# A change to a kernel

A Trainium2 kernel in Tile. Each change is traced through the code before it is run; then its result is given, and at the end why.

## The inputs

From the reference program:

~~~python
D_MODEL = 1024
BATCH = 1
SEQ = 256
DEPTH = 1
N_MIXERS = 2
MLSTM_HEADS = 4
MLSTM_DK = 128
MLSTM_DV = D_MODEL // MLSTM_HEADS
MLSTM_CHUNK = 128
QK_WIDTH = MLSTM_HEADS * MLSTM_DK
V_WIDTH = MLSTM_HEADS * MLSTM_DV
N_GATE_COLS = 4 * MLSTM_HEADS
MLSTM_IN_WIDTH = 2 * QK_WIDTH + 2 * V_WIDTH + N_GATE_COLS
FORGET_BIAS = 3.0
POOL_WINDOWS = (2, 4, 8, 16)
POOL_GROUPS = len(POOL_WINDOWS)
POOL_GROUP_WIDTH = D_MODEL // POOL_GROUPS
D_FF = 4 * D_MODEL
PLE_DIM = 256
N_MLSTM_LAYERS = (DEPTH + N_MIXERS - 1) // N_MIXERS
N_POOL_LAYERS = DEPTH // N_MIXERS
EPS = 1e-6
CHUNK = 64
Q_BLOCK = 128
FOX_HEADS = 8
FOX_HEAD_DIM = 64
FOX_WIDTH = FOX_HEADS * FOX_HEAD_DIM
RWKV_HEADS = 8
RWKV_HEAD_DIM = 64
RWKV_WIDTH = RWKV_HEADS * RWKV_HEAD_DIM
W_LORA = 64
A_LORA = 64
G_LORA = 128
GN_EPS = 64e-5
PEER_HEADS = 8
PEER_N_KEYS = 128
PEER_N_EXPERTS = PEER_N_KEYS * PEER_N_KEYS
PEER_HALF = 128
PEER_TOPK = 16
PEER_TOKEN_BLOCK = 128
DN_ALPHA = (2 * DEPTH) ** 0.25
LN_EPS = 1e-5
def setup_inputs(seed=0):
    out = dict(first_inputs(seed))
    for name, value in second_inputs(seed + 1).items():
        if name != "x":
            out[name + "_2"] = value
    return out
def setup_inputs(seed=0):
    import zlib
    import numpy as np
    out = dict(_drawn_inputs(seed))
    spreads = {}
    factors = {'norm_ple': 5.877,
     'ple_gate_b': 26.945,
     'fox_f_bias_2': 38.144,
     'rwkv_w2_2': 8.0,
     'rwkv_k_k_2': 37.732,
     'rwkv_k_a_2': 3.901,
     'rwkv_ln_g_2': 4.872,
     'rwkv_ln_b_2': 33.527,
     'ln1_b_2': 3.963,
     'ln2_b_2': 5.682}
    for name, (base, spread) in spreads.items():
        noise = np.random.default_rng([zlib.crc32(name.encode()), seed]).standard_normal(out[name].shape)
        drawn = base * np.exp(spread * noise) if base else spread * noise
        out[name] = __import__('jax').numpy.asarray(drawn.astype(out[name].dtype))
    for name, factor in factors.items():
        out[name] = (out[name] * factor).astype(out[name].dtype)
    return out
~~~

## The kernel

This version passes the check below. Parts that the changes do not touch are left out, as marked.

~~~python
import math
from contextlib import ExitStack
from itertools import chain
import concourse.bass as bass
import concourse.tile as tile
from concourse import mybir
from concourse._compat import with_exitstack
F = mybir.dt.float32
R = mybir.dt.float32r
BF = mybir.dt.bfloat16
I32 = mybir.dt.int32
U32 = mybir.dt.uint32
AF = mybir.ActivationFunctionType
OP = mybir.AluOpType
PSUM = bass.MemoryType.PSUM
S, D = 256, 1024
# ... lines 17 to 19 left out
def block_kernel(ctx: ExitStack, tc: tile.TileContext, I, out):
    nc = tc.nc
    V, A, T, G = nc.vector, nc.scalar, nc.tensor, nc.gpsimd
    fixed = ctx.enter_context(tc.tile_pool(name="fixed", bufs=1))
    xap = ctx.enter_context(tc.tile_pool(name="xap", bufs=1))
    wst, xts = ExitStack(), ExitStack()
    const = wst.enter_context(tc.tile_pool(name="const", bufs=1, side="right"))
    sm = wst.enter_context(tc.tile_pool(name="sm", bufs=4, side="right"))
    wraw = wst.enter_context(tc.tile_pool(name="wraw", bufs=4, side="right"))
    WF = 1056
    rings = [(wst.enter_context(tc.tile_pool(name="wsp", bufs=3, side="right")), WF)]
# ... lines 31 to 53 left out
    def cmp_const(nm, src, val, op, pool=const):
        t = pool.tile([128, 128], F, name=nm)
        V.tensor_scalar(t, src, float(val), None, op0=op)
        return t
    ident = fixed.tile([128, 128], F, name="ident")
    G.tensor_scalar(ident, jp, 0.0, None, op0=OP.is_equal)
# ... lines 60 to 63 left out
    for nm, n in (("norm_mlp", 8), ("norm_ple", 8), ("norm_final", 8),
                  ("mlstm_head_norm", 8), ("rwkv_mu_2", 14), ("rwkv_a0_2", 4),
                  ("rwkv_k_k_2", 4), ("rwkv_k_a_2", 4), ("rwkv_r_k_2", 4)):
# ... lines 67 to 74 left out
    def row_const(nm, src1d, n, pool=const, **kw):
        t = pool.tile([128, n], F, name=nm, **kw)
        G.dma_start(out=t, in_=bcast(src1d, n))
        return t
    man0 = ExitStack()
    man0.enter_context(tc.manual_schedule(engines=MAN | {mybir.EngineType.Activation}))
# ... lines 81 to 84 left out
        for _ in range(n):
# ... lines 86 to 103 left out
        V.tensor_scalar(t, v.bitcast(I32), 1, None, op0=OP.logical_shift_right)
# ... lines 105 to 129 left out
    def to_T(h, tbs, gain, tag="xt", nk=8, pool=xtp, cs=None, lazy=False, bank=pb):
        x1 = pool.tile([128, nk, S], R, tag=tag + "1", name=tag + "1")
        x2 = pool.tile([128, nk, S], R, tag=tag + "2", name=tag + "2")
# ... lines 133 to 162 left out
    def wload(W, k0, kn, pieces, eng=None, tags=("w1", "w2")):
# ... lines 164 to 167 left out
        w1, w2 = (ring.tile([128, width], R, tag=w, name="w") for w in tags)
# ... lines 169 to 174 left out
        A.activation(out=w1[:, :kn * cn], in_=raw[:, :kn * cn], func=AF.Copy)
# ... lines 176 to 179 left out
        T.matmul(o, lhsT=a1, rhs=b1, start=start, stop=False)
        T.matmul(o, lhsT=a1, rhs=b2, start=False, stop=False)
        T.matmul(o, lhsT=a2, rhs=b1, start=False, stop=stop)
    def gemm(W, pieces, xt, jobs, nk=8, pair=None, order=None):
        x1, x2 = xt
# ... lines 185 to 191 left out
        for n, k0 in enumerate(order):
            kn = min(kc, nk - k0)
            w1, w2 = wload(W, k0, kn, pieces)
            if pair is not None and n + 1 < len(order):
                pair(order[n + 1])
            for kk in range(kn):
                k = k0 + kk
                for n, (o, bank, t, a, b) in enumerate(jobs):
                    st = k == order[0] and first[bank] == n
# ... lines 201 to 240 left out
        A.activation(out=e, in_=ab, func=AF.Exp, scale=-1.0)
        l = sm.tile([128, n, m], F, tag="ls2", name="ls2", bufs=1)
        A.activation(out=l, in_=e, func=AF.Ln, bias=1.0)
        o = sm.tile([128, n, m], F, tag="ls3", name="ls3", bufs=1)
        V.scalar_tensor_tensor(o, src, 0.0, l, op0=OP.min, op1=OP.subtract)
# ... lines 246 to 249 left out
    mp = mx.enter_context(tc.tile_pool(name="mlstm", bufs=1))
    mw = mx.enter_context(tc.tile_pool(name="mlstm_w", bufs=2))
    gTp = pb()
    ops = [pa(), pa()]
    x1, x2, pair = to_T(x0, (0, 1), "norm_mix", lazy=True)
    xt = x1, x2
# ... lines 256 to 262 left out
    man0.close()
    rbc = row_bc(rstd, "rbc")
    vec_ps = pb()
    T.transpose(vec_ps[:, :128], vecs_raw, ident)
    V.tensor_copy(vecs, vec_ps[:, :128])
    gT = mp.tile([16, S], F, name="gT")
    A.activation(out=gT, in_=gTp[:16, :S], func=AF.Copy)
    gps = pb()
    for t in range(2):
        T.transpose(gps[:, t * 16:(t + 1) * 16], gT[:, t * 128:(t + 1) * 128], ident[:16, :16])
# ... lines 273 to 283 left out
    so = mp.tile([128, 2, D], F, name="so")
    for t in range(2):
        A.activation(out=so[:, t, 512:1024], in_=ops[t], func=AF.Sigmoid, scale=rstd[:, t:t + 1])
# ... lines 287 to 312 left out
    for t in range(2):
        o = grp[:8, t * 128:(t + 1) * 128]
        T.matmul(o, lhsT=gp[:, t, 0], rhs=ident, start=True, stop=False)
        T.matmul(o, lhsT=gp[:, 1 - t, 1], rhs=anti, start=False, stop=True)
# ... lines 317 to 327 left out
    for t in range(2):
        T.matmul(mps[:, t * 8:(t + 1) * 8], lhsT=mr[:, 128 + t * 128:256 + t * 128], rhs=ident[:8, :8],
# ... lines 330 to 338 left out
    A.activation(out=em, in_=em, func=AF.Exp, scale=-1.0)
# ... lines 340 to 346 left out
    for h in range(H):
# ... lines 348 to 351 left out
        for d in range(2):
            mb = pb()
            for t in range(2):
                col = mt[:, t, h:h + 1] if d == 0 else mt[:, 1 - t, 4 + h:5 + h]
                T.matmul(mb[:, t * 128:(t + 1) * 128], lhsT=col.to_broadcast([128, 128]),
                         rhs=ident if d == 0 else anti, start=True, stop=True)
# ... lines 358 to 366 left out
            A.activation(out=e, in_=e, func=AF.Exp, scale=-1.0)
            p = mp.tile([128, 384], F, name=f"pt{h}_{d}")
# ... lines 369 to 381 left out
    for c in range(2):
        ps = tok_gemm(w_in, 1024 + c * 512, xt)
        for t in range(2):
            A.activation(out=vt[:, t, 2 * c:2 * c + 2, 0:256], in_=ps[t].rearrange("p (h v) -> p h v", h=2),
                         func=AF.Copy, scale=rstd[:, t:t + 1])
    hh = mp.tile([128, 2, D], F, name="hh")
    hs = mp.tile([128, 8], F, name="hs")
    hv = mp.tile([128, 8], F, name="hv")
    def heads(t, h0):
        for h in (h0, h0 + 1):
# ... lines 392 to 403 left out
            A.activation(out=o, in_=nps[0][:, 0:256], func=AF.Copy, scale=rd[:, 0:1])
            V.scalar_tensor_tensor(o, nps[1][:, 0:256], rd[:, 1:2], o, op0=OP.mult, op1=OP.add)
            junk = jkp.tile([128, D], BF, tag="junk", name="junk")
            c = h // 2 * 4 + t * 2 + h % 2
            A.activation(out=junk[:, :256], in_=o, func=AF.Square, accum_out=hs[:, c:c + 1])
# ... lines 409 to 427 left out
    for t in range(2):
        A.activation(out=so[:, t, 0:512], in_=ps[t], func=AF.Sigmoid, scale=rstd[:, t:t + 1])
# ... lines 430 to 432 left out
    h1 = res.tile([128, 2, D], F, tag="h", name="h1")
    x1, x2, pair = to_T(h1, (0, 1), "norm_mlp", lazy=True, bank=pa)
    xt = x1, x2
    for c in range(2):
        ps = tok_gemm(I["mlstm_w_out"][0], c * 512, ht, order=(4, 6, 0, 2),
# ... lines 438 to 442 left out
    mx.close()
    rstd = rms_stats(h1)
    r2 = sm.tile([128, 2], F, tag="r2", name="r2", bufs=1)
    V.tensor_tensor(r2, rstd, rstd, op=OP.mult)
    with tc.tile_pool(name="mlp", bufs=2) as lp:
        acc = [[pa() for c in range(2)] for t in range(2)]
        def hidden(n0):
            p4 = feat_gemm(I["mlp_w1"][0], ((n0 * 128, 512),), xt, pb)
            s1 = lp.tile([128, 4, S], R, tag="s1", name="s1")
            s2 = lp.tile([128, 4, S], R, tag="s2", name="s2")
            for q in range(2):
# ... lines 454 to 458 left out
                o2 = s2[:, q * 2:q * 2 + 2].rearrange("p a b -> p (a b)")
                A.activation(out=o1, in_=sq, func=AF.Copy)
                V.tensor_tensor(o2, sq, o1.bitcast(F), op=OP.subtract)
            return s1, s2
# ... lines 463 to 488 left out
        T.transpose(ps[:, :128], l0, ident)
# ... lines 490 to 501 left out
        V.tensor_scalar(dec, dec, dmid, None, op0=OP.subtract)
        for n0 in range(0, 32, 4):
            s1, s2 = nxt
            if n0 < 28:
                nxt = hidden(n0 + 4)
            for k in range(4):
                w1, w2 = wload(I["mlp_w2"][0], n0 + k, 1, ((0, D),))
                for t in range(2):
                    ts = slice(t * 128, (t + 1) * 128)
                    for c in range(2):
                        cs = slice(c * 512, (c + 1) * 512)
                        mm3(acc[t][c], (s1[:, k, ts], s2[:, k, ts]), (w1[:, 0, cs], w2[:, 0, cs]),
                            n0 + k == 0, n0 + k == 31)
        h2 = res.tile([128, 2, D], F, tag="h", name="h2")
        for t in range(2):
            for c in range(2):
                V.scalar_tensor_tensor(h2[:, t, c * 512:(c + 1) * 512], acc[t][c], r2[:, t:t + 1],
                                       h1[:, t, c * 512:(c + 1) * 512], op0=OP.mult, op1=OP.add)
    ALPHA = 2.0 ** 0.25
    nf_bc = row_const("nf_bc", I["norm_final"], D, res, tag="row")
    xa = xap.tile([128, 2, D], F, name="xa")
    plx = ExitStack()
    lp = plx.enter_context(tc.tile_pool(name="ple", bufs=1))
    pr = lp.tile([128, 2, 256], F, name="pr")
    nc.sync.dma_start(out=pr, in_=row_major(I["p"][0, 0]))
    p1, p2 = to_T(pr, (0, 1), None, tag="pt", nk=2, pool=lp)
    pw = lp.tile([128, 2, D], F, name="pw")
    for c in range(2):
        ps = tok_gemm(I["ple_w"][0], c * 512, (p1, p2), nk=2, bank=pb)
        for t in range(2):
            A.activation(out=pw[:, t, c * 512:(c + 1) * 512], in_=ps[t], func=AF.Copy)
    xt = to_T(h2, (0, 1), "norm_ple", bank=pa)
    rstd = rms_stats(h2)
    fvx, wszx = ExitStack(), ExitStack()
    fv = fvx.enter_context(tc.tile_pool(name="fox_v", bufs=1, side="right"))
    vF = fv.tile([128, 2, 512], F, name="vF")
    rings[:] = rings * 3 + [(wszx.enter_context(tc.tile_pool(name="wsz", bufs=2, side="right")), D)] * 2
    turn[0] = 0
    h3 = res.tile([128, 2, D], F, tag="h", name="h3")
    Wg = I["ple_gate_w"][0]
    nfs = lp.tile([128, D], F, name="nfs")
    A.activation(out=nfs, in_=nf_bc, func=AF.Copy, scale=ALPHA * math.sqrt(D))
    ss = sm.tile([128, 2, 2], F, tag="ss4", name="ss4")
    def gated(t, c, ps):
# ... lines 546 to 549 left out
        A.activation(out=z, in_=z, func=AF.Sigmoid)
# ... lines 551 to 553 left out
        junk = jkp.tile([128, D], BF, tag="junk", name="junk")
        A.activation(out=junk[:, :512], in_=h3[:, t, cs], func=AF.Square, accum_out=ss[:, t, c:c + 1])
        yield
    def normed(t, ps):
        yield from gated(t, 1, ps)
        v = sm.tile([128, 1], F, tag="lnv", name="lnv")
        V.scalar_tensor_tensor(v, ss[:, t, 0:1], D * 1e-6, ss[:, t, 1:2], op0=OP.add, op1=OP.add)
# ... lines 561 to 566 left out
    for t, ps in enumerate(tok_gemm(Wg, 0, xt)):
        for _ in gated(t, 0, ps):
            pass
    man0 = ExitStack()
    man0.enter_context(tc.manual_schedule(engines=MAN))
    values_w, norms = [], []
    def norm_next(t, n=1):
        for _ in range(n):
            next(norms[t], None)
    def chained(t, ps):
        norms.append(normed(t, ps))
        if t == 0:
            values_w.append(wload(I["w_in_2"][0], 0, 2, ((1024, 512),)))
# ... lines 580 to 584 left out
    W2 = I["w_in_2"][0]
    x1, x2, pair = to_T(xa, (0, 1), None, cs=1.0 / ALPHA, lazy=True)
    xt = x1, x2
# ... lines 588 to 590 left out
    def values_load(m):
        if m:
            values_w.append(wload(W2, 2 * m, 2, ((1024, 512),), G if m < 3 else V))
        return values_w[m]
    def values(t, ps):
        A.activation(out=vF[:, t], in_=ps, func=AF.Copy)
# ... lines 597 to 601 left out
    man0.close()
    wszx.close()
    rings[:] = rings[:1]
    plx.close()
    b1.close()
    mid = ExitStack()
    m2 = mid.enter_context(tc.tile_pool(name="mid", bufs=1))
    yf1 = m2.tile([128, 4, S], R, name="yf1")
    yf2 = m2.tile([128, 4, S], R, name="yf2")
    yr = [[m2.tile([128, 4, 128], R, name=f"yr{t}{i}") for i in range(2)] for t in range(2)]
    sgp = mid.enter_context(tc.tile_pool(name="sgp", bufs=1))
    mixp = ExitStack()
    rp = mixp.enter_context(tc.tile_pool(name="rwkv", bufs=1))
    rwx = ExitStack()
    rw = rwx.enter_context(tc.tile_pool(name="rwkv_f", bufs=1))
    RB = 1544
    lo_raw = rw.tile([128, 512], F, name="lo_raw")
    A.dma_start(out=lo_raw[0:64], in_=I["rwkv_w2_2"][0])
    A.dma_start(out=lo_raw[64:128], in_=I["rwkv_a2_2"][0])
    g2 = rp.tile([128, 512], F, name="g2")
    A.dma_start(out=g2, in_=I["rwkv_g2_2"][0])
    w0_bc = rw.tile([128, 512], F, tag="vT", name="w0_bc")
    A.dma_start(out=w0_bc, in_=bcast(I["rwkv_w0_2"][0], 512))
    lng = rp.tile([128, 512], F, name="lng")
    A.dma_start(out=lng, in_=bcast(I["rwkv_ln_g_2"][0], 512))
    lnb = rp.tile([128, 512], F, name="lnb")
    A.dma_start(out=lnb, in_=bcast(I["rwkv_ln_b_2"][0], 512))
# ... lines 629 to 633 left out
    A.dma_start(out=fb, in_=I["fox_f_bias_2"][0].rearrange("(p o) -> p o", o=1))
    def shifted(dst, c0):
# ... lines 636 to 644 left out
        for b in range(n):
            f = c0 // 128 + b
            ps = bps[b // 2][:, (b % 2) * S:(b % 2 + 1) * S]
            A.activation(out=dst[:, b], in_=ps, func=AF.Copy, scale=omu[:, f:f + 1])
# ... lines 649 to 655 left out
    A.activation(out=tw, in_=lor[0:64, 0], func=AF.Tanh)
    sgl = rp.tile([128, S], F, name="sgl")
    A.activation(out=sgl, in_=lor[:, 1], func=AF.Sigmoid)
# ... lines 659 to 661 left out
        T.matmul(ps, lhsT=tw[:, t * 128:(t + 1) * 128], rhs=lo_raw[0:64], start=True, stop=True)
        V.tensor_tensor(sw[:, t], ps, w0_bc, op=OP.add)
    A.activation(out=sw, in_=sw, func=AF.Sigmoid)
# ... lines 665 to 668 left out
        A.activation(out=aT[:, f], in_=ps[:, :S], func=AF.Sigmoid, bias=vec("rwkv_a0_2", f))
    kn = rp.tile([128, 4, S], F, name="kn")
    for f in range(4):
        A.activation(out=kn[:, f], in_=kT_[:, f], func=AF.Square, scale=vec("rwkv_k_k_2", f))
# ... lines 673 to 681 left out
    for b in range(2):
        ps = pb()
        for j in range(2):
            f = 2 * b + j
            for t in range(2):
                T.transpose(ps[:, j * S + t * 128:j * S + (t + 1) * 128], rn[:, t, f], ident)
# ... lines 688 to 701 left out
    for f in range(4):
# ... lines 703 to 709 left out
        A.activation(out=Pe, in_=p3, func=AF.Exp)
        A.activation(out=Pi, in_=p3, func=AF.Exp, scale=-1.0)
# ... lines 712 to 714 left out
        V.tensor_tensor(b_, b_, a_, op=OP.mult)
        V.tensor_tensor(c2(b_), c2(b_), Pi[:, :, 1:129], op=OP.mult)
        V.tensor_scalar(a_, a_, -1.0, vec("rwkv_k_a_2", f), op0=OP.add, op1=OP.mult)
        V.scalar_tensor_tensor(a_, a_, 1.0, k_, op0=OP.add, op1=OP.mult)
# ... lines 719 to 725 left out
        for i, src in enumerate((vT[:, f, 0:128], vT[:, f, 128:256], b_[:, 0:128], k_[:, 0:128])):
            T.transpose(ps[:, i * 128:(i + 1) * 128], src, ident)
        fs = slice(f * 128, (f + 1) * 128)
        p4 = ps.rearrange("p (i t) -> p i t", i=4)
        A.activation(out=vtok[:, :, fs], in_=p4[:, 0:2], func=AF.Copy)
        A.activation(out=bktok[:, :, fs], in_=p4[:, 2:4], func=AF.Copy)
    bon = rp.tile([128, 2, 8], F, name="bon")
    V.tensor_copy(bon, bps[:, :16].rearrange("p (t h) -> p t h", t=2))
    foxp = ExitStack()
    fp = foxp.enter_context(tc.tile_pool(name="fox", bufs=1))
    fw = foxp.enter_context(tc.tile_pool(name="fox_w", bufs=2))
    qF = fp.tile([128, 4, S], F, name="qF")
    kF = fp.tile([128, 4, S], F, name="kF")
    for dst, c0 in ((qF, 0), (kF, 512)):
        for b, ps in enumerate(feat_gemm(W2, ((c0, 512),), xt)):
            A.activation(out=dst[:, 2 * b:2 * b + 2], in_=ps.rearrange("p (k t) -> p k t", k=2), func=AF.Copy)
    ps = pb()
    for t in range(2):
        T.transpose(ps[:, t * 8:(t + 1) * 8], fT[:, t * 128:(t + 1) * 128], ident[:8, :8])
# ... lines 745 to 765 left out
    for i in range(3):
        V.tensor_copy(sel[32 * i:32 * i + 8], ident[32 * i:32 * i + 8, 32 * i:32 * i + 8])
    idb = fp.tile([128, 128], BF, name="idb")
    V.tensor_copy(idb, ident)
    negb = fp.tile([128, 128], BF, name="negb")
    V.tensor_scalar(negb, jp, 0.0, -BIG, op0=OP.is_gt, op1=OP.mult)
    for f in range(4):
        yps = pb()
        for h in (2 * f, 2 * f + 1):
# ... lines 775 to 781 left out
            nm = fw.tile([128, 2], F, tag="nm", name="nm")
            su = fw.tile([128, 2], F, tag="su", name="su")
            P = fw.tile([128, 384], F, tag="P", name="P")
            V.tensor_reduce(out=nm[:, 0:1], in_=sc[:, 0:128], op=OP.max, axis=mybir.AxisListType.X)
            V.tensor_reduce(out=nm[:, 1:2], in_=sc[:, 128:384], op=OP.max, axis=mybir.AxisListType.X)
            V.tensor_scalar(nm, nm, -0.125, None, op0=OP.mult)
            for t, o0, n in ((0, 0, 128), (1, 128, 256)):
                A.activation(out=P[:, o0:o0 + n], in_=sc[:, o0:o0 + n], func=AF.Exp, scale=0.125,
                             bias=nm[:, t:t + 1], accum_out=su[:, t:t + 1])
# ... lines 791 to 794 left out
            for j in range(3):
                T.transpose(tp[:, j * 128:(j + 1) * 128], P[:, j * 128:(j + 1) * 128], ident)
            pT = fw.tile([128, 384], F, tag="pT", name="pT")
            A.activation(out=pT, in_=tp[:, :384], func=AF.Copy)
# ... lines 799 to 802 left out
        A.activation(out=yf1[:, f], in_=yps[:, :S], func=AF.Copy)
        V.tensor_tensor(yf2[:, f], yps[:, :S], yf1[:, f].bitcast(F), op=OP.subtract)
    foxp.close()
    fvx.close()
    rwx.close()
    rl_ = mixp.enter_context(tc.tile_pool(name="rwkv_l", bufs=2))
# ... lines 809 to 812 left out
    def build(g):
        MM, Y = {}, {}
        MMs[g], Ys[g] = MM, Y
        for c in range(2):
            ts = slice(c * 128, (c + 1) * 128)
            Y[c] = rl_.tile([128, 4, 128], F, tag="Y", name="Y", bufs=4)
            for h in range(4):
# ... lines 820 to 827 left out
                V.tensor_tensor(Y[c][:, h], Y[c][:, h], ident, op=OP.add)
                MM[c, h] = m
                yield
    def inverse(g):
        MM, Y, X = MMs[g], Ys[g], {}
        for b in range(1, 7):
            for c in range(2):
                px = pb()
                for h in range(4):
                    T.transpose(px[:, h * 128:(h + 1) * 128], Y[c][:, h], ident)
                X[c] = rl_.tile([128, 4, 128], F, tag="X", name="X")
                A.activation(out=X[c], in_=q4(px), func=AF.Copy)
# ... lines 840 to 853 left out
    def recur(g, c, pa):
# ... lines 855 to 866 left out
        A.activation(out=Z, in_=zp[:, :256], func=AF.Copy)
# ... lines 868 to 871 left out
        A.activation(out=SA, in_=sp[:, :256], func=AF.Copy)
# ... lines 873 to 895 left out
    def finish(g, c, yp, pa):
# ... lines 897 to 901 left out
        st = sm.tile([128, 4, 6], F, tag="gst", name="gst")
        ag = sm.tile([128, 4, 2], F, tag="gag", name="gag")
        for h in range(4):
            V.bn_stats(out=st[:, h], in_=yp[:, cols(h)])
        for h in range(4):
            V.bn_aggr(out=ag[:, h], in_=st[:, h:h + 1])
# ... lines 908 to 914 left out
        V.tensor_tensor(h4(yt), h4(yt), bc(rsqrt(va, 4)), op=OP.mult)
        V.tensor_tensor(yt, yt, vb_, op=OP.add)
# ... lines 917 to 920 left out
        for j in range(2):
            T.transpose(ps[:, j * 128:(j + 1) * 128], yt[:, j * 128:(j + 1) * 128], ident)
        p3 = ps[:, :256].rearrange("p (k t) -> p k t", k=2)
        ks = slice(2 * g, 2 * g + 2)
        A.activation(out=yr[c][0][:, ks], in_=p3, func=AF.Copy)
        V.tensor_tensor(yr[c][1][:, ks], p3, yr[c][0][:, ks].bitcast(F), op=OP.subtract)
    sg = sgp.tile([128, 2, 2, D], F, name="sg")
# ... lines 928 to 931 left out
    xts.close()
    rings.append((wst.enter_context(tc.tile_pool(name="wsx", bufs=3, side="right")), D))
    def pieces(W, c0, nk):
        return [wload(W, k0, 2, ((c0, 512),)) for k0 in range(0, nk, 2)]
    def tile_gemm(ws, x12, order):
        o = pa()
        for k in order:
            w1, w2 = ws[k // 2]
            mm3(o, (x12[0][:, k], x12[1][:, k]), (w1[:, k % 2], w2[:, k % 2]), k == order[0], k == order[-1])
        return o
    for _ in build(0):
        pass
    more1 = build(1)
    for n, _ in enumerate(inverse(0)):
        if n >= 2 and n % 2 == 0:
            next(more1, None)
    for _ in more1:
        pass
    for n, _ in enumerate(inverse(1)):
# ... lines 951 to 956 left out
    for c in range(2):
        cs = slice(c * 512, (c + 1) * 512)
        ps = tok_gemm(I["p_fox_2"][0], c * 512, (yf1, yf2), nk=4)
        for t in range(2):
            V.tensor_tensor(sg[:, t, 0, cs], ps[t], sg[:, t, 0, cs], op=OP.mult)
    wp = [pieces(I["p_rwkv_2"][0], c * 512, 4) for c in range(2)]
    mixp.close()
    rings[:] = [rings[(turn[0] + i) % 2] for i in range(2)]
    rings.append((wst.enter_context(tc.tile_pool(name="wsy", bufs=2, side="right")), D))
    rings0 = list(rings)
    rings[:] = [rings[i] for i in (0, 1, 2, 0, 2)]
    turn[0] = 0
    stp_ = wst.enter_context(tc.tile_pool(name="stage", bufs=4, side="right"))
    lnp = wst.enter_context(tc.tile_pool(name="ln1", bufs=1, side="right"))
    ln = {}
    for nm in ("ln1_g_2", "ln1_b_2"):
        ln[nm] = row_const(nm, I[nm][0], D, lnp)
    def half_T(src, c):
        ps = pb()
        for k in range(4):
            T.transpose(ps[:, k * 128:(k + 1) * 128], src[:, (4 * c + k) * 128:(4 * c + k + 1) * 128], ident)
        return ps.rearrange("p (k t) -> p k t", k=4)
    wo = [pieces(I["w_o_2"][0], 0, 8)]
    mT = []
    for t in range(2):
        h1_, h2_ = [stp_.tile([128, 8, 128], R, tag="st", name=f"st{i}") for i in range(2)]
        mT.append((h1_, h2_))
        for c in range(2):
# ... lines 985 to 989 left out
            p3 = half_T(sg[:, t, 0], c)
            A.activation(out=h1_[:, ks], in_=p3, func=AF.Copy)
            V.tensor_tensor(h2_[:, ks], p3, h1_[:, ks].bitcast(F), op=OP.subtract)
    mid.close()
    rcx.close()
    pe_ = ctx.enter_context(tc.tile_pool(name="peer", bufs=1))
    late = ExitStack()
    ub = ctx.enter_context(tc.tile_pool(name="ub", bufs=6))
    tk = late.enter_context(tc.tile_pool(name="topk", bufs=1))
    wo.append([wload(I["w_o_2"][0], 0, 2, ((512, 512),))])
    rings[:] = [(ub, D)]
    wo[1] += [wload(I["w_o_2"][0], k0, 2, ((512, 512),), tags=("u", "u")) for k0 in (2, 4, 6)]
    qx = ExitStack()
    qp = qx.enter_context(tc.tile_pool(name="query", bufs=1))
    xF = stp_.tile([128, 8, S], F, name="xF", bufs=1)
    MMS = (*range(2, 48, 3), *range(50, 124, 4))
    utab, vtab = I["peer_u_2"][0], I["peer_v_2"][0]
    vhalf = vtab.rearrange("e (a d) -> (e a) d", a=2)
    io = pe_.tile([128, 128], F, name="io")
    G.iota(io, pattern=[[1, 128]], base=0, channel_multiplier=0, allow_small_or_imprecise_dtypes=True)
    idx_u, idx_v, ex_all, gate_all, hd_all, sc_all, c_all, tr_all = ({} for _ in range(8))
    for t in range(2):
        idx_u[t] = pe_.tile([128, 128], I32, name=f"idxu{t}")
        idx_v[t] = pe_.tile([128, 128], I32, name=f"idxv{t}")
        ex_all[t] = pe_.tile([128, 2, 128], F, name=f"ex{t}")
        gate_all[t] = pe_.tile([128, 128], F, name=f"gate{t}")
        hd_all[t] = pe_.tile([128, 128], F, name=f"hd{t}")
        c_all[t] = pe_.tile([128, 128], F, name=f"c{t}")
# ... lines 1018 to 1022 left out
    for j in range(2):
        nc.sync.dma_start(out=skr[:, 8 * j:8 * j + 8], in_=I["peer_sub_keys_2"][0, 4 * j:4 * j + 4].rearrange("h s k d -> k (h s) d"))
    def keys(h):
        ps = pb()
        for i in range(4):
            T.transpose(ps[:, i * 128:(i + 1) * 128], skr[:, 2 * h + i], ident)
        A.activation(out=skT[:, 2 * h:2 * h + 4], in_=ps.rearrange("p (a b) -> p a b", a=4), func=AF.Copy)
    keys(0)
    Wq = I["peer_w_q_2"][0]
# ... lines 1032 to 1036 left out
    def query(h, t):
        ps = pa()
        for k in range(8):
            for j in range(2):
                w = wq[h // 2, k // 2][:, k % 2, (h % 2) * 256 + j * 128:(h % 2) * 256 + (j + 1) * 128]
                T.matmul(ps[:, j * 128:(j + 1) * 128], lhsT=w, rhs=xF[:, k, t * 128:(t + 1) * 128],
# ... lines 1043 to 1046 left out
        A.activation(out=q, in_=ps[:, :256].rearrange("p (j t) -> p j t", j=2), func=AF.Copy)
# ... lines 1048 to 1050 left out
        A.activation(out=sc_all[t][:, h], in_=ps[:, :256].rearrange("p (j k) -> p j k", j=2), func=AF.Copy)
        yield
    x2 = xa
    bst = pe_.tile([128, 2, 2, 6], F, name="bst")
    def add_half(t, c, o):
        z = xa[:, t, c * 512:(c + 1) * 512]
        V.tensor_tensor(z, o, z, op=OP.add)
        V.bn_stats(out=bst[:, t, c], in_=z)
    def first_norm(t):
        ag = sm.tile([128, 2], F, tag="bnag", name="bnag", bufs=2)
        V.bn_aggr(out=ag, in_=bst[:, t])
# ... lines 1062 to 1064 left out
        if t == 0:
            nm = sm.tile([128, 1], F, tag="nmu", name="nmu", bufs=2)
            V.tensor_scalar(nm, ag[:, 0:1], -1.0, None, op0=OP.mult)
        for c in range(2):
            z = xa[:, t, c * 512:(c + 1) * 512]
            g = ln["ln1_g_2"][:, c * 512:(c + 1) * 512]
            if t == 0 and c == 0:
                A.activation(out=z, in_=z, func=AF.Identity, bias=nm)
# ... lines 1073 to 1078 left out
        for c in range(2):
            z = xa[:, t, c * 512:(c + 1) * 512]
            V.scalar_tensor_tensor(z, z, rs, ln["ln1_b_2"][:, c * 512:(c + 1) * 512], op0=OP.mult, op1=OP.add)
            yield from range(3 if t else 0)
            A.activation(out=xF[:, 4 * c:4 * c + 4, t * 128:(t + 1) * 128], in_=half_T(xa[:, t], c), func=AF.Copy)
            yield
    rings = rings0
    wq_load(0, [wraw.tile([128, WF], F, tag="raw", name="raw") for _ in range(4)])
    man = ctx.enter_context(ExitStack())
    man.enter_context(tc.manual_schedule(engines=MAN))
# ... lines 1089 to 1091 left out
    for _ in first_norm(0):
        pass
    for c in range(1, 4):
        wq_load(c, [r.tile([128, n], R, tag=w, name="raw").bitcast(F) for r, n in rings[:2] for w in ("w1", "w2")])
    for _ in query(0, 0):
        pass
    o1.append(tile_gemm(wo[1], mT[1], (*range(2, 8), 0, 1)))
    for h in (2, 4, 6):
        keys(h)
    for _ in chain(*(query(h, 0) for h in range(1, 4))):
# ... lines 1102 to 1132 left out
    def experts(t, h0, nh, bp, tif, a, b, w):
# ... lines 1134 to 1159 left out
        V.scalar_tensor_tensor(idx_u[t][:, cs], ex[:, 0], 128.0, ex[:, 1], op0=OP.mult, op1=OP.add)
        yield
    def select(t, h0, nh, early=False):
# ... lines 1163 to 1169 left out
        for h in range(nh):
            rows = [(sc[:, h0 + h, j], tv[:, h, j], ti[:, h, j]) for j in range(2)]
            yield from top8(rows)
            if early:
                tif = tk.tile([128, 1, 2, 8], F, tag="tif8", name="tif8")
                V.tensor_copy(tif, ti[:, :, :, :8])
                yield from top8(best(candidates(tv, 1, 8)))
                yield from experts(t, h0, 1, bp, tif, 0, 8, 8)
                yield
            yield from next8(rows)
        tif = places(ti, nh)
        yield
        cand = candidates(tv, nh, 16)
        yield
        yield from top8(best(cand))
        yield from next8(best(cand))
        nm = tk.tile([128, 2], F, tag="nm", name="nm")[:, :nh]
        V.tensor_scalar(nm, bs[:, :, 0], -1.0, None, op0=OP.mult)
        su = tk.tile([128, 2], F, tag="su", name="su")[:, :nh]
        gate = gate_all[t][:, hs].rearrange("p (h k) -> p h k", h=nh)
        for h in range(nh):
            A.activation(out=gate[:, h], in_=bs[:, h], func=AF.Exp, bias=nm[:, h:h + 1], accum_out=su[:, h:h + 1])
        yield from experts(t, h0, nh, bp, tif, 8 if early else 0, 16, 16)
        ready.update((t, h0 + h) for h in range(nh))
        V.tensor_scalar(idx_v[t][:, hs], idx_u[t][:, hs], 2.0, 1.0, op0=OP.mult, op1=OP.add)
        V.reciprocal(out=su, in_=su)
        yield
# ... lines 1197 to 1202 stand in the diff
            return stp_.tile([128, 8, 128], R, tag="st", name="ust").bitcast(F).rearrange("p k t -> p (k t)")
        return ub.tile([128, D], R, tag="u", name="u").bitcast(F)
# ... lines 1205 to 1214 stand in the diff
                T.transpose(ps[:, k * 128:(k + 1) * 128], u[:, (k0 + k) * 128:(k0 + k + 1) * 128], ident)
# ... lines 1216 to 1227 stand in the diff
        jk = ub.tile([128, D], BF, tag="jk", name="jk", bufs=1)
        V.scalar_tensor_tensor(jk, u, 1.0, x2[:, t], op0=OP.mult, op1=OP.mult,
                               accum_out=hd_all[t][:, s:s + 1])
    LS = 112
    def slots_T(t, a, i, n=128):
        ps = pb()
        T.transpose(ps[:n, :128], a, ident)
        A.activation(out=tr_all[t][:n, i], in_=ps[:n, :128], func=AF.Copy, scale=-1.0 if i == 1 else 1.0)
    def weights(t, a, b):
        c_ = c_all[t][:, a:b]
# ... lines 1238 to 1249 stand in the diff
            e1 = gt_.tile([128, 128], F, tag="e1", name="e1")[:ns]
            V.tensor_scalar(e1, io[:ns], tr_all[t][:ns, 0, n:n + 1], tr_all[t][:ns, 2, n:n + 1],
# ... lines 1252 to 1275 stand in the diff
    def paced(gen, steps, n):
        for i in range(n):
            advance(gen, steps * (i + 1) // n - steps * i // n)
            yield
    ONE, TWO = 31, 47
    def others():
        for h in range(4, 8):
            for _ in query(h, 0):
                yield from pause(6)
        yield from first_norm(1)
        for h in range(8):
            for _ in query(h, 1):
                yield from pause(4)
    def pause(n):
        yield from range(n)
    for n, _ in enumerate(select(0, 0, 1, True)):
        if n == 40:
            add_half(1, 0, o1[0])
    add_half(1, 1, o1[1])
    qs = others()
    s1 = select(0, 1, 1)
    s2 = chain(select(0, 2, 1), select(0, 3, 1), *(select(0, h, 2) for h in (4, 6)), select(1, 0, 2))
    later = chain(paced(s1, ONE, 9), paced(s2, 2 * ONE, 24), paced(s2, TWO, 22), paced(s2, 2 * TWO, 58))
    due = {}
# ... lines 1300 to 1306 stand in the diff
            u_diag(*due.pop(n))
        advance(qs)
        advance(later)
    assert not due
    advance(s2, 1000)
# ... lines 1312 to 1362 stand in the diff
            slots_T(1, c_all[1][:, :LS], 2, LS)
# ... lines 1364 to 1373 stand in the diff
        w = ub.tile([128, D], R, tag="u", name="w").bitcast(F)
        wt[b] = w.rearrange("p (b c) -> p b c", b=2)
        nc.sync.dma_start(out=wt[b], in_=vtab[b * 256:(b + 1) * 256, 0:512].rearrange("(b p) c -> p b c", p=128))
# ... lines 1377 to 1406 stand in the diff
        z = x2[:, t, :512]
        if t == 0:
            V.scalar_tensor_tensor(z, z, ALPHA, acc[t], op0=OP.mult, op1=OP.add)
        else:
            V.tensor_tensor(z, z, acc[t], op=OP.add)
        yield
        V.bn_stats(out=st[:, t, 0], in_=z)
        yield
    def last_norm(t):
        z = x2[:, t]
        ag = sm.tile([128, 2], F, tag="bnag", name="bnag", bufs=2)
        V.bn_aggr(out=ag, in_=st[:, t])
        v = sm.tile([128, 1], F, tag="lnv", name="lnv")
        V.tensor_scalar(v, ag[:, 1:2], 1e-5, None, op0=OP.add)
        nm = sm.tile([128, 1], F, tag="nmu", name="nmu", bufs=2)
        V.tensor_scalar(nm, ag[:, 0:1], -1.0, None, op0=OP.mult)
        for c in range(2):
            cs = slice(c * 512, c * 512 + 512)
            if t and c:
                V.scalar_tensor_tensor(z[:, cs], z[:, cs], ag[:, 0:1], ln["ln2_g_2"][:, cs], op0=OP.subtract, op1=OP.mult)
            else:
                A.activation(out=z[:, cs], in_=z[:, cs], func=AF.Identity, bias=nm)
                G.tensor_tensor(z[:, cs], z[:, cs], ln["ln2_g_2"][:, cs], op=OP.mult)
        yield
        for rs in rsqrt_steps(v, 1):
            yield
        for c in range(2):
            cs = slice(c * 512, c * 512 + 512)
            if t:
                V.scalar_tensor_tensor(z[:, cs], z[:, cs], rs, ln["ln2_b_2"][:, cs], op0=OP.mult, op1=OP.add)
            else:
                A.activation(out=z[:, cs], in_=z[:, cs], func=AF.Copy, scale=rs)
# ... lines 1439 to 1449 stand in the diff
                dense(t, b)
                dense(t, b + 1)
        if b < 62:
            for _ in range((b // 2 + 1) * VN // 31 - b // 2 * VN // 31):
                v_next()
    for b in range(58, 64):
        dense(1, b)
    while v_next():
        if left[0] < END:
            advance(end)
    advance(end, 1000)
    for _ in chain(low_half(1), last_norm(1)):
        pass
    man.close()
_INS = ["x", "p", "norm_mix", "norm_mlp", "norm_ple", "norm_final", "mlstm_w_in", "mlstm_b_gates",
        "mlstm_head_norm", "mlstm_w_out", "mlp_w1", "mlp_w2", "ple_w", "ple_gate_w", "ple_gate_b",
        "w_in_2", "fox_f_bias_2", "rwkv_mu_2", "rwkv_w0_2", "rwkv_w2_2", "rwkv_a0_2", "rwkv_a2_2",
        "rwkv_g2_2", "rwkv_k_k_2", "rwkv_k_a_2", "rwkv_r_k_2", "rwkv_ln_g_2", "rwkv_ln_b_2", "p_fox_2",
        "p_rwkv_2", "w_o_2", "ln1_g_2", "ln1_b_2", "peer_w_q_2", "peer_sub_keys_2", "peer_u_2",
        "peer_v_2", "ln2_g_2", "ln2_b_2"]
_OUT = ((1, S, D), "float32")
def kernel(**inputs):
    import numpy as _np
    import concourse.bacc as _bacc
    import concourse.tile as _tile
    from concourse import mybir as _mybir
    from concourse.bass_utils import run_bass_kernel_spmd as _run
# ... lines 1477 to 1487 left out
~~~

## The check

Each version is built for the chip and then run in the instruction-level simulator with its race detector on. The run must end, and the outputs must be finite and agree with the reference within bounds. A version can fail by a data race, a semaphore race, a deadlock, NaN or inf, wrong values, a read of memory that it has not written, or a refusal by the build. The simulator fills memory that was never written with NaN and refuses most reads of bytes that still belong to an earlier tile. Tile gives a tile its slot at its first write; tiles of one tag take their slots in the order in which the code first writes them, while other ready work may be reordered; a deadlock over slots is found when the kernel is built.

## Change 1, to the kernel above

~~~diff
--- before.py
+++ after.py
@@ -1197,6 +1197,8 @@
         V.tensor_tensor(gate, gate, su[:, :, None].to_broadcast([128, nh, 16]), op=OP.mult)
         yield
     def u_tile(t, s):
+        if t and second and s % 15 >= 6:
+            return second[0].tile([128, D], F, tag="u", name="ust", bufs=9)
         if t == 0 and s % 12 >= 10:
             return rings[2][0].tile([128, D], R, tag="w2", name="ust").bitcast(F)
         if t == 0 and s % 12 >= 6:
@@ -1205,10 +1207,14 @@
     def gather(dst, tab, idx, s):
         G.indirect_dma_start(out=dst, out_offset=None, in_=tab,
                              in_offset=bass.IndirectOffsetOnAxis(ap=idx[:, s:s + 1], axis=0))
-    def u_mm(s):
-        u = u_tile(0, s)
-        gather(u, utab, idx_u[0], s)
-        uT = rings[2][0].tile([128, D], R, tag="w1", name="uT").bitcast(F).rearrange("p (k t) -> p k t", k=8)
+    def u_mm(t, s):
+        u = u_tile(t, s)
+        gather(u, utab, idx_u[t], s)
+        if t:
+            uT, xT = second[0].tile([128, D], F, tag="uT", name="uT", bufs=2), second[1]
+        else:
+            uT, xT = rings[2][0].tile([128, D], R, tag="w1", name="uT").bitcast(F), xF[:, :, :128]
+        uT = uT.rearrange("p (k t) -> p k t", k=8)
         for k0 in range(0, 8, 4):
             ps = pb()
             for k in range(4):
@@ -1216,12 +1222,12 @@
             A.activation(out=uT[:, k0:k0 + 4], in_=ps.rearrange("p (k t) -> p k t", k=4), func=AF.Copy)
         o = pa()
         for k in range(8):
-            T.matmul(o[:, :128], lhsT=uT[:, k], rhs=xF[:, k, :128], start=k == 0, stop=k == 7)
+            T.matmul(o[:, :128], lhsT=uT[:, k], rhs=xT[:, k], start=k == 0, stop=k == 7)
         return o
-    def u_diag(o, s):
+    def u_diag(o, t, s):
         jk = ub.tile([128, D], BF, tag="jk", name="jk", bufs=1)
         V.scalar_tensor_tensor(jk[:, :128], o[:, :128], 1.0, ident, op0=OP.mult, op1=OP.mult,
-                               accum_out=hd_all[0][:, s:s + 1])
+                               accum_out=hd_all[t][:, s:s + 1])
     def u_dot(t, s):
         u = u_tile(t, s)
         gather(u, utab, idx_u[t], s)
@@ -1238,12 +1244,12 @@
         A.activation(out=c_, in_=hd_all[t][:, a:b], func=AF.Gelu)
         V.tensor_tensor(c_, c_, gate_all[t][:, a:b], op=OP.mult)
     def spread_low(t, q):
-        g = AT[:, t * 128 + q * 4:t * 128 + q * 4 + 4]
+        g = AT[t][:, q * 4:q * 4 + 4]
         for n in range(4):
             A.activation(out=g[:, n], in_=io, func=AF.Square, bias=tr_all[t][:, 1, q * 4 + n:q * 4 + n + 1])
         A.activation(out=g, in_=g, func=AF.Relu, scale=-1.0, bias=1.0)
     def spread(t, q, ns=128):
-        g = AT[:, t * 128 + q * 4:t * 128 + q * 4 + 4]
+        g = AT[t][:, q * 4:q * 4 + 4]
         ps = pb()
         for i in range(4):
             n = q * 4 + i
@@ -1252,24 +1258,24 @@
                             op0=OP.is_equal, op1=OP.mult)
             T.matmul(ps[:, i * 128:(i + 1) * 128], lhsT=g[:ns, i], rhs=e1, start=True, stop=True)
         A.activation(out=g, in_=ps.rearrange("p (t i) -> p t i", t=4), func=AF.Copy)
-    def v_load(t, s):
-        p = vd if more and s % 2 else vb
-        v = p.tile([128, 512], F, tag="v", name="v")
-        gather(v, vhalf, idx_v[t], s)
-        return v, c_all[t][:, s:s + 1]
-    def v_add(t, s):
-        v, c_ = v_load(t, s)
-        V.scalar_tensor_tensor(x2[:, t, 512:], v, c_, x2[:, t, 512:], op0=OP.mult, op1=OP.add)
-        if t == 1 and s >= LS:
-            w = vd.tile([128, 512], F, tag="v", name="v")
+    turns = [0]
+    def v_tile():
+        turns[0] += 1
+        if turns[0] % 8 < 3:
+            return hw.tile([128, D], F, tag="h", name="v")[:, :512]
+        return vd.tile([128, 512], F, tag="v", name="v")
+    def v_load(s):
+        v = v_tile()
+        gather(v, vhalf, idx_v[1], s)
+        return v
+    def v_add(s, v):
+        c_ = c_all[1][:, s:s + 1]
+        V.scalar_tensor_tensor(x2[:, 1, 512:], v, c_, x2[:, 1, 512:], op0=OP.mult, op1=OP.add)
+        if s >= LS:
+            w = v_tile()
             gather(w, vhalf, idx_l, s - LS)
-            V.scalar_tensor_tensor(x2[:, t, :512], w, c_, x2[:, t, :512], op0=OP.mult, op1=OP.add)
-    def v_mm(s):
-        v, c_ = v_load(0, s)
-        dg = gt_.tile([128, 128], F, tag="dg", name="dg", bufs=3)
-        A.activation(out=dg, in_=ident, func=AF.Copy, scale=c_)
-        T.matmul(acc2, lhsT=dg, rhs=v, start=s == 0, stop=s == NV2 - 1)
-    more = []
+            V.scalar_tensor_tensor(x2[:, 1, :512], w, c_, x2[:, 1, :512], op0=OP.mult, op1=OP.add)
+    second = []
     def advance(gen, n=1):
         for _ in range(n):
             next(gen, None)
@@ -1300,7 +1306,7 @@
     for n in range(128):
         assert (0, n // 16) in ready
         if n in MMS:
-            due[n + 3] = (u_mm(n), n)
+            due[n + 3] = (u_mm(0, n), 0, n)
         else:
             u_dot(0, n)
         if n in due:
@@ -1312,51 +1318,80 @@
     advance(qs, 1000)
     qx.close()
     wst.close()
-    atp = ctx.enter_context(tc.tile_pool(name="atp", bufs=1, side="right"))
+    at0 = ctx.enter_context(tc.tile_pool(name="at0", bufs=1, side="right"))
     gt_ = ctx.enter_context(tc.tile_pool(name="onehot", bufs=6, side="right"))
-    vb = ctx.enter_context(tc.tile_pool(name="vb", bufs=5, side="right"))
+    hw = ctx.enter_context(tc.tile_pool(name="hw", bufs=3, side="right"))
     sm = ctx.enter_context(tc.tile_pool(name="sm2", bufs=2, side="right"))
-    AT = atp.tile([128, S, 128], F, name="AT")
+    secx = ExitStack()
+    sec = secx.enter_context(tc.tile_pool(name="sec", bufs=1, side="right"))
+    AT = [at0.tile([128, 128, 128], F, name="AT0")]
+    xF1 = sec.tile([128, 8, 128], F, name="xF1")
+    for c in range(2):
+        A.activation(out=xF1[:, 4 * c:4 * c + 4], in_=half_T(x2[:, 1], c), func=AF.Copy)
+    second += [sec, xF1]
     weights(0, 0, 128)
     for i, a in enumerate((ex_all[0][:, 0], ex_all[0][:, 1], c_all[0])):
         slots_T(0, a, i)
     acc2 = pa()
-    NV2 = 84
-    VM, SP = (30, 30, 24), 2
-    vm = iter(range(NV2))
-    low0, high0 = iter(range(32)), iter(range(32))
     low1, high1 = iter(range(32)), iter(range(32))
+    SP = 2
     def spread_next(f, it, t, *a):
         q = next(it, None)
         if q is not None:
             f(t, q, *a)
-    def vm_next(n):
-        for _ in range(n):
-            s = next(vm, None)
-            if s is not None:
-                v_mm(s)
+    hs_, hb = {}, iter(range(64))
+    def hload():
+        b = next(hb, None)
+        if b is None:
+            return
+        if second and b % 7 >= 3:
+            w = sec.tile([128, D], F, tag="h", name="wh", bufs=4)
+        else:
+            w = hw.tile([128, D], F, tag="h", name="wh")
+        hs_[b] = w.rearrange("p (b c) -> p b c", b=2)
+        nc.sync.dma_start(out=hs_[b], in_=vtab[b * 256:(b + 1) * 256, 512:].rearrange("(b p) c -> p b c", p=128))
+    def hdense(b):
+        w = hs_.pop(b)
+        for i in range(2):
+            n = b * 2 + i
+            T.matmul(acc2, lhsT=AT[0][:, :, n], rhs=w[:, i], start=n == 0, stop=n == 127)
     s2 = chain(*(select(1, h, 2) for h in (2, 4, 6)))
-    later = paced(s2, 3 * TWO, 62)
+    SEL, HN = 78, 64
+    MMS1 = range(1, 64, 2)
+    later = paced(s2, 3 * TWO, SEL)
     for n in range(128):
         assert (1, n // 16) in ready
-        u_dot(1, n)
-        if n < 64:
+        if n in MMS1:
+            due[n + 3] = (u_mm(1, n), 1, n)
+        else:
+            u_dot(1, n)
+        if n in due:
+            u_diag(*due.pop(n))
+        if n < SEL:
             advance(later)
-            vm_next((n + 1) * VM[0] // 64 - n * VM[0] // 64)
-            if n % 2:
-                spread_next(spread_low, low0, 0)
-        elif n < LS:
-            vm_next((n - 63) * VM[1] // (LS - 64) - (n - 64) * VM[1] // (LS - 64))
-        else:
-            vm_next((n - LS + 1) * VM[2] // (128 - LS) - (n - LS) * VM[2] // (128 - LS))
-        if n == 64:
+        if n < 64 and n % 2 == 0:
+            spread_low(0, n // 2)
+            spread(0, n // 2)
+        if n == HN - 8:
+            for _ in range(3):
+                hload()
+        if n >= HN:
+            hload()
+            hdense(n - HN)
+        if n == SEL:
             advance(s2, 1000)
+            late.close()
+            vd = ctx.enter_context(tc.tile_pool(name="vd", bufs=5))
+            for nm in ("ln2_g_2", "ln2_b_2"):
+                ln[nm] = row_const(nm, I[nm][0], D, vd, bufs=1)
+            second.clear()
+            secx.close()
+            at1 = ctx.enter_context(tc.tile_pool(name="at1", bufs=1, side="right"))
+            AT.append(at1.tile([128, 128, 128], F, name="AT1"))
             for i in range(2):
                 slots_T(1, ex_all[1][:, i], i)
-        if 64 <= n < LS:
-            for _ in range((n - 63) * 32 // (LS - 64) - (n - 64) * 32 // (LS - 64)):
-                spread_next(spread, high0, 0)
-                spread_next(spread_low, low1, 1)
+        if SEL < n < LS:
+            spread_next(spread_low, low1, 1)
         if n == LS:
             weights(1, 0, LS)
         if n == LS + 1:
@@ -1364,10 +1399,7 @@
         if n >= LS + 2:
             for _ in range(SP):
                 spread_next(spread, high1, 1, LS)
-    assert not any(next(i, None) is not None for i in (low0, high0, low1))
-    late.close()
-    vd = ctx.enter_context(tc.tile_pool(name="vd", bufs=5, side="right"))
-    more.append(1)
+    assert next(low1, None) is None and not due
     acc = [pa(), pa()]
     wt = {}
     def vload(b):
@@ -1377,30 +1409,33 @@
     def dense(t, b):
         for i in range(2):
             n = b * 2 + i
-            T.matmul(acc[t], lhsT=AT[:, t * 128:(t + 1) * 128, n], rhs=wt[b][:, i], start=n == 0, stop=n == 127)
-    for b in range(6):
+            T.matmul(acc[t], lhsT=AT[t][:, :, n], rhs=wt[b][:, i], start=n == 0, stop=n == 127)
+    vq = iter([*range(LS, 128), *range(LS)])
+    ahead = [(s, v_load(s)) for s in [next(vq) for _ in range(6)]]
+    PRE = 6
+    for b in range(PRE):
         vload(b)
-    vm_next(1000)
-    V.scalar_tensor_tensor(x2[:, 0, 512:], x2[:, 0, 512:], ALPHA, acc2, op0=OP.mult, op1=OP.add)
     A.activation(out=x2[:, 1], in_=x2[:, 1], func=AF.Copy, scale=ALPHA)
     weights(1, LS, 128)
     idx_l = pe_.tile([128, 128 - LS], I32, name="idxl")
     V.tensor_scalar(idx_l, idx_v[1][:, LS:], -1.0, None, op0=OP.add)
     for q in high1:
         spread(1, q, LS)
-    vs = iter([(0, s) for s in range(NV2, 128)] + [(1, s) for s in (*range(LS, 128), *range(LS))])
-    for nm in ("ln2_g_2", "ln2_b_2"):
-        ln[nm] = row_const(nm, I[nm][0], D, vd, bufs=1)
+    V.scalar_tensor_tensor(x2[:, 0, 512:], x2[:, 0, 512:], ALPHA, acc2, op0=OP.mult, op1=OP.add)
     st = pe_.tile([128, 2, 2, 6], F, name="st")
-    left = [128 - NV2 + 128]
+    V.bn_stats(out=st[:, 0, 1], in_=x2[:, 0, 512:])
+    left = [128]
     def v_next():
-        v = next(vs, None)
-        if v is None:
+        s = next(vq, None)
+        if s is not None:
+            ahead.append((s, v_load(s)))
+        if not ahead:
             return False
-        v_add(*v)
+        s, v = ahead.pop(0)
+        v_add(s, v)
         left[0] -= 1
-        if v in ((0, 127), (1, LS - 1)):
-            V.bn_stats(out=st[:, v[0], 1], in_=x2[:, v[0], 512:])
+        if s == LS - 1:
+            V.bn_stats(out=st[:, 1, 1], in_=x2[:, 1, 512:])
         return True
     o2 = out[0].rearrange("(t p) d -> t p d", p=128)
     def low_half(t):
@@ -1439,11 +1474,11 @@
                 G.tensor_tensor(z[:, cs], z[:, cs], ln["ln2_b_2"][:, cs], op=OP.add)
             nc.sync.dma_start(out=o2[t][:, cs], in_=z[:, cs])
     end = chain(low_half(0), last_norm(0))
-    END = 14
-    VN = 160
+    END = 10
+    VN = 112
     for b in range(0, 64, 2):
         for i in (b, b + 1):
-            if i >= 6:
+            if i >= PRE:
                 vload(i)
         for t in range(2):
             if t == 0 or b < 58:
~~~

### Trace

1. Hunks in order.
 - `u_tile`: for t=1 while `second` is non-empty, s%15>=6 takes pool `sec`, tag "u", 9 bufs.
 - `u_mm`/`u_diag`: gain t; t=1 uses `sec` tag "uT" (2 bufs) and `xF1`.
 - `spread_low`/`spread`: `AT` becomes a list of per-t tiles.
 - `v_load`, `v_add`, `v_tile`: second-half values of t=1 come from `hw` tag "h" (3 bufs) or `vd` tag "v" (5 bufs); `v_mm` is gone.
 - Main t=1 loop: pools `at0`, `hw`, `sec`, later `vd` and `at1`; `hload`/`hdense` accumulate into `acc2`; at n=78 `late` and `secx` close.
 - Tail: `ahead` holds six prefetched tiles; `v_next` loads one and consumes one; END=10, VN=112.

2. Space on the right side. Before: AT 256·128·4=131072, e1 3072, dg 1536, vb 10240, together 145920 bytes. After: AT0 65536, e1 3072, hw 12288, and sec with xF1 4096 + u 36864 + uT 8192 + h 16384 = 65536, together 146432. Growth is 512 bytes, and AT1 (65536) replaces sec exactly. With `vd` the later total also grows by 512. The left-side total has omitted lines, so no fault follows from this.

3. Ready assertions. `paced(s2, 141, 78)` has taken 32·141//78=57 steps before n=32, and the code allows 47 (`TWO`) for one two-head select. Before n=64 it has 115, against 94. The remainder is drained at n=78, before n=96. These close.

4. t=1 matmul scores. MMS1 ends at 63, so its last diagonal is at n=66, before `second.clear()` at 78. `xF1` is written by both `half_T` copies before the first `u_mm(1, 1)`. PSUM: u_mm(5) runs while o(3) waits for n=6, so two score tiles plus `acc2` are held from `pa`; the MLP held four at once in `acc`. This closes.

5. AT[0] against `hdense`. `spread_low(0, n//2)` and `spread(0, n//2)` at even n below 64 give q=0..31, so all 128 slots are written before `hdense(0)` at n=64. `acc2` starts at column block n=0 and stops at 127. hload: b=0,1,2 at n=56, then b=n-61, so b=63 is loaded at n=124 and consumed at n=127. Indices close.

6. Does anything from `sec` outlive `secx.close()`? At n=78 `hload()` runs before the SEL block, so `second` is still set. It loads b=17, and 17%7=3 selects `sec`. `hdense(17)` comes at n=81, after the close and after `AT1` is placed on those bytes. A release that depends on all accessors would make AT1's first write at n=79 on ScalarE wait for that matmul, which needs only AT[0] and the loaded data. The printed lines do not show how a closed pool treats a later reader. This is a possible fault, left open.

7. After n=78 every hload uses `hw`. At n=82 b=21 wants a slot while 18, 19 and 20 are held, and `hdense(18)` follows in the code. Only the sync queue waits; TensorE needs nothing from load 21, so it frees 18. This closes.

8. Tail slots. Turn numbers: the six `ahead` tiles are turns 1..6. In call j of `v_next`, up to j=17, the new v is turn 5+2j. While s>=112, which holds for the first 16 items, `v_add` also takes a w tile at turn 6+2j. Remainders 0, 1, 2 mod 8 go to `hw`, remainders 3..7 to `vd`.
 - j=1: v turn 7 (vd), item 1 consumed, w turn 8 (hw). Held vd: 3,4,5,6,7, five. Fits.
 - j=6: v turn 17 (hw), item 6 consumed, w turn 18 (hw). Held hw: 9,17,18, three. Fits.
 - j=7: v turn 19 (vd), item 7 (turn 7) consumed. Held vd: 11,13,15,19, plus w turn 20 (remainder 4, vd), five. Fits only because slots come from a free pool.

9. j=8. The new v is turn 21 (vd). Item 8 is turn 9 (remainder 1, `hw`), so consuming it frees no vd slot. `ahead` then holds turns 11, 13, 15, 17, 19, 21. Turn 17 is in `hw`; 11, 13, 15, 19, 21 have remainders 3, 5, 7, 3, 5, so all five `vd` slots are held. Since item 8 has s=119>=112, `w = v_tile()` takes turn 22, remainder 6, a sixth `vd` tile.

10. Can a slot free itself? The first write of w is `gather(w, vhalf, idx_l, s - LS)` on GpSimd. It needs the reader of some held vd tile to finish; the earliest is turn 11, read by `v_add` at j=9 on VectorE. In code order VectorE first has the j=8 add `x2[:, 1, :512], w, c_`, which waits for that gather. The cycle is: gather(22) waits for add(11); add(11) stands behind add(w22) on VectorE; add(w22) waits for gather(22).

11. Is the VectorE order fixed? `man.enter_context(tc.manual_schedule(engines=MAN))` covers this region until `man.close()`. The definition of MAN is left out. The hand-paced interleaving of vector work, and `MAN | {...Activation}` adding only ScalarE elsewhere, point to VectorE being in it. If it were not, add(11) touches the other half of x2 and could move ahead.

12. Other tail items. `idx_l` is written before the first w gather. The first six gathers precede it but use only `idx_v[1]`. `bn_stats` for t=0 half 1 follows the `acc2` combination. The hw slots taken by turns 1 and 2 follow hdense reads at n=125 and n=126. These close.

13. Weighing. Step 9's count is fixed by printed numbers: six tiles in a tag of five, with the sixth needed before any of the five is released in VectorE's code order. The b=17 tile after the pool close is the other risk, with an effect not shown. The forecast is a slot deadlock found when the kernel is built.

Verdict before the run: it deadlocks (chance of passing: 11 in 100).

### Result

The version deadlocked.

~~~text
DeadlockException: Deadlock detected!
Tile v_12285 (needed by I-12288, InstDMACopy from kernel.py::1208) is waiting for a slot of tag 'v' (without tag= or offset=, a tile's tag is its name) of pool 'vd' (bufs=5); all of that tag's slots are held by v_12164, v_12168, v_12172, v_12260, v_12280.
Tile v_12323 (needed by I-12326, InstDMACopy from kernel.py::1208) is waiting for a slot of tag 'h' of pool 'hw' (bufs=3); all of that tag's slots are held by v_12270, v_12313, v_12318.
If the tiles on a line above must be live at the same time, raise bufs= for their tag or give some of them another tag.
  line 1519, in kernel: with _tile.TileContext(nc) as tc:
~~~

## Trying a fix

Steps 8 to 10 find this fault, but it bites at j=3. On the `vd` line the waiting v_12285 fits turn 12, the w tile. Turns 4, 5, 6, 7 and 11 fit v_12164, v_12168, v_12172, v_12260 and v_12280. The `hw` line follows. Repair: allocate in use order.

~~~diff
--- before.py
+++ after.py
@@ -1265,15 +1265,14 @@
             return hw.tile([128, D], F, tag="h", name="v")[:, :512]
         return vd.tile([128, 512], F, tag="v", name="v")
-    def v_load(s):
+    def v_load(s, low):
         v = v_tile()
-        gather(v, vhalf, idx_v[1], s)
+        if low:
+            gather(v, vhalf, idx_l, s - LS)
+        else:
+            gather(v, vhalf, idx_v[1], s)
         return v
-    def v_add(s, v):
-        c_ = c_all[1][:, s:s + 1]
-        V.scalar_tensor_tensor(x2[:, 1, 512:], v, c_, x2[:, 1, 512:], op0=OP.mult, op1=OP.add)
-        if s >= LS:
-            w = v_tile()
-            gather(w, vhalf, idx_l, s - LS)
-            V.scalar_tensor_tensor(x2[:, 1, :512], w, c_, x2[:, 1, :512], op0=OP.mult, op1=OP.add)
+    def v_add(s, low, v):
+        z = x2[:, 1, :512] if low else x2[:, 1, 512:]
+        V.scalar_tensor_tensor(z, v, c_all[1][:, s:s + 1], z, op0=OP.mult, op1=OP.add)
     second = []
     def advance(gen, n=1):
@@ -1411,6 +1410,8 @@
             n = b * 2 + i
             T.matmul(acc[t], lhsT=AT[t][:, :, n], rhs=wt[b][:, i], start=n == 0, stop=n == 127)
-    vq = iter([*range(LS, 128), *range(LS)])
-    ahead = [(s, v_load(s)) for s in [next(vq) for _ in range(6)]]
+    idx_l = pe_.tile([128, 128 - LS], I32, name="idxl")
+    V.tensor_scalar(idx_l, idx_v[1][:, LS:], -1.0, None, op0=OP.add)
+    vq = iter([(s, low) for s in (*range(LS, 128), *range(LS)) for low in range(2 if s >= LS else 1)])
+    ahead = [(*j, v_load(*j)) for j in [next(vq) for _ in range(6)]]
     PRE = 6
     for b in range(PRE):
@@ -1418,6 +1419,4 @@
     A.activation(out=x2[:, 1], in_=x2[:, 1], func=AF.Copy, scale=ALPHA)
     weights(1, LS, 128)
-    idx_l = pe_.tile([128, 128 - LS], I32, name="idxl")
-    V.tensor_scalar(idx_l, idx_v[1][:, LS:], -1.0, None, op0=OP.add)
     for q in high1:
         spread(1, q, LS)
@@ -1427,11 +1426,12 @@
     left = [128]
     def v_next():
-        s = next(vq, None)
-        if s is not None:
-            ahead.append((s, v_load(s)))
         if not ahead:
             return False
-        s, v = ahead.pop(0)
-        v_add(s, v)
+        for _ in range(2 if ahead[0][0] >= LS else 1):
+            j = next(vq, None)
+            if j is not None:
+                ahead.append((*j, v_load(*j)))
+            s, low, v = ahead.pop(0)
+            v_add(s, low, v)
         left[0] -= 1
         if s == LS - 1:
~~~

Both halves now pass through one first-in-first-out queue, with six tiles ahead and at most seven live. Any eight consecutive turns name three `hw` and five `vd` slots, so each slot a gather awaits is freed by an add earlier in the code. `idx_l` moves before the first gathers; no space is added. The main remaining risk is the b=17 tile read after `secx.close()`, which the deadlock may have hidden. Chance of passing: 77 in 100.

The patched version passed the check.

The run confirms that the build finds no slot deadlock and the check passes; the patched version was not run on a chip. The patch cures the fault. It gives up some look-ahead: while s>=112, six tiles ahead are three pairs, not six items. The earlier `idx_l` write was not tested alone. The forecast's "freed by an add" is false for turns 1, 2 and 8: those `hw` slots wait for `hdense` matmuls.

## Why change 1 failed

Code rule: a slot frees only after its tile's last reader, so, where one engine consumes the tiles in code order, a tile that it consumes before older tiles of its tag cannot wait for one of their slots. `v_tile()` inside `v_add` broke this once `ahead` held older tiles. Before the change nothing was held ahead: each `v_add` loaded its `v`, consumed it, and only then drew `w`.

On a chip. The build stops while the instructions are being ordered, so no program exists and nothing reaches a chip.

The trace in hindsight. Step 9's argument, with step 10's cycle, decided it. The count jams first at j=3, which step 8 skipped by testing only j=1, 6 and 7. Recounted, its figures for those trips hold. Step 2's last but one sentence, on the growth with `vd`, is false for the right side: the change drops `side="right"` from `vd`, so that growth of 512 holds only for both sides together. The outcome did not turn on it.

Step 11 rested on the left-out MAN. The deadlock fits VectorE keeping code order. Step 6's doubt, b=17 read by `hdense(17)` after `secx.close()`, is not settled by the failing build. The patched version keeps those lines and passed the check. So `hdense(17)` read the right bytes in that run; the printed lines do not show which wait keeps AT1's first write behind it.

To carry over. When a prefetch queue and a second tile drawn inside the consumer share a tag by a turn counter, count the held slots on every trip, through the start-up and then a full counter period, not on samples. Where one engine consumes the tiles in code order, a tile needed mid-consume must not wait on slots that only later consumes release.
